# A change to a kernel

A Trainium2 kernel in raw Bass. Each change is traced through the code before it is run; then its result is given, and at the end why.

## The inputs

From the reference program:

~~~python
D_MODEL = 1024
BATCH = 1
SEQ = 256
DEPTH = 2
CHUNK = 64
MEM_LEN = 256
Q_BLOCK = 128
N_MIXERS = 2
DA_HEADS = 6
DA_HEAD_DIM = 64
DA_WIDTH = DA_HEADS * 2 * DA_HEAD_DIM
HG_HEADS = 6
HG_KEY_DIM = 128
HG_VAL_DIM = 128
HG_KEY_WIDTH = HG_HEADS * HG_KEY_DIM
HG_VAL_WIDTH = HG_HEADS * HG_VAL_DIM
MEM_HEADS = 4
MEM_HEAD_DIM = 64
MEM_WIDTH = MEM_HEADS * MEM_HEAD_DIM
MIX_WIDTH = DA_WIDTH + MEM_WIDTH
D_FF_DENSE = 2816
N_EXPERTS = 8
TOP_K = 2
D_FF_EXPERT = 3584
EPS = 1e-6
MASK_VALUE = -1e30
N_A = (DEPTH + 1) // 2
N_B = DEPTH // 2
F32 = jnp.float32
RET_HEADS = 4
RET_DK = 256
RET_DV = 512
RET_CHUNK = 128
MLA_HEADS = 8
MLA_NOPE = 128
MLA_ROPE = 64
MLA_V = 128
MLA_Q_RANK = 256
MLA_KV_RANK = 256
ATTN_Q_BLOCK = 128
MOBA_HEADS = 16
MOBA_DH = D_MODEL // MOBA_HEADS
MOBA_BLOCK = 256
MOBA_TOPK = 3
MOBA_Q_CHUNK = 32
ROPE_THETA = 10000.0
LN_EPS = 1e-5
RMS_EPS = 1e-6
NEG = -1e30
DN_ALPHA = (2.0 * DEPTH) ** 0.25
DN_BETA = (8.0 * DEPTH) ** -0.25
N_ODD = DEPTH // 2
def setup_inputs(seed=0):
    out = dict(first_inputs(seed))
    for name, value in second_inputs(seed + 1).items():
        if name != "x":
            out[name + "_2"] = value
    for name, value in third_inputs(seed + 2).items():
        if name != "x":
            out[name + "_3"] = value
    return out
def setup_inputs(seed=0):
    import zlib
    import numpy as np
    out = dict(_drawn_inputs(seed))
    spreads = {}
    factors = {'a_mem_norm': 8.0,
     'b_out_norm': 3.324,
     'b_mem_norm': 8.0,
     'q_norm_even_2': 8.0,
     'kv_norm_even_2': 8.0,
     'norm_post_3': 2.958,
     'mlstm_conv_b_3': 2.692}
    for name, (base, spread) in spreads.items():
        noise = np.random.default_rng([zlib.crc32(name.encode()), seed]).standard_normal(out[name].shape)
        drawn = base * np.exp(spread * noise) if base else spread * noise
        out[name] = __import__('jax').numpy.asarray(drawn.astype(out[name].dtype))
    for name, factor in factors.items():
        out[name] = (out[name] * factor).astype(out[name].dtype)
    return out
~~~

## The kernel

This version passes the check below. Parts that the changes do not touch are left out, as marked.

~~~python
from contextlib import ExitStack, contextmanager
import numpy as np
import concourse.bass as bass
from concourse import mybir
F32 = mybir.dt.float32
F32R = mybir.dt.float32r
I32 = mybir.dt.int32
U32 = mybir.dt.uint32
ACT = mybir.ActivationFunctionType
ALU = mybir.AluOpType
AX_X = mybir.AxisListType.X
ds = bass.ds
P = 128
S = 256
TT = S // P
D = 1024
DC = D // P
SLOTS = 3
SLOT = 4096
STAGE_SEMS = (range(148, 190), range(190, 232))
NEG = -1e30
# ... lines 22 to 31 left out
    causal = np.where(t[None, :] <= t[:, None], 0.0, NEG)
# ... lines 33 to 42 left out
    sums, masks = [np.where(j > tt, 1.0, 0.0)], []
    for half in (64, 32, 16, 8, 4, 2, 1):
# ... lines 45 to 55 left out
    half = np.zeros((P, P))
# ... lines 57 to 64 left out
    c["freq"] = np.stack([np.repeat(ret[:64], 2), np.repeat(ret[64:], 2), np.tile(ang, 4)], 1)
# ... lines 66 to 68 left out
    c["experts"] = np.tile(np.arange(8.0), (P, 1))
# ... lines 70 to 72 left out
    rows, at = [], {}
    def add(key, name, offset, n):
        at[key] = sum(r[2] for r in rows)
# ... lines 76 to 92 left out
COLUMN_ROWS, COL = column_table()
N_COLS = sum(r[2] for r in COLUMN_ROWS)
class Fields:
    pass
class Order:
    def __init__(self, eng, sem):
        self.eng, self.sem, self.n = eng, sem, 0
    def __call__(self, instruction):
        instruction.then_inc(self.sem, 1)
        self.n += 1
        self.eng.wait_ge(self.sem, self.n)
class Stage:
    def __init__(self, nc, block, stack, sems):
        self.nc, self.block, self.stack, self.sems, self.n = nc, block, stack, sems, 0
    def sem(self, name):
        s = self.stack.enter_context(self.nc.semaphore(name, num=self.sems[self.n]))
        self.n += 1
        return s
@contextmanager
def stage(k, name):
# ... lines 113 to 117 left out
                def _(pool):
                    pool.sem_clear(k.used_sems)
# ... lines 120 to 125 left out
def run(kind, w, c0, src, evict, on="act", count=1, width=512, nk=DC, k0=0, acc=1, n=S, tiles=TT,
        rows=P, loads=None, bias=None, pieces=None, source=None, halves=None):
    half = nk // 2
    def whole(p):
        def part(a, b):
            rows = w[(k0 + a) * P:(k0 + b) * P, :].rearrange("(k p) c -> p k c", p=P)
            cols = c0 + p * width
# ... lines 133 to 137 left out
    r.kind, r.src, r.evict, r.on, r.count, r.width, r.nk = kind, src, evict, on, count, width, nk
    r.kinds = halves or (kind, kind)
    r.acc, r.n, r.tiles, r.rows, r.loads, r.bias = acc, n, tiles, rows, loads or whole, bias
# ... lines 141 to 152 left out
    r.pieces = pieces
# ... lines 154 to 165 left out
class Stream:
    def __init__(self, k):
        self.k = k
        self.jobs = []
# ... lines 170 to 172 left out
        self.at = 0
# ... lines 174 to 182 left out
    def place(self, r, i, j):
        m, per = Fields(), r.per_turn
        m.r, m.j, m.i = r, j, i
        m.p = i * per + j
        m.number = i * per + (r.first + j)
        m.slot = (r.first + j) % SLOTS
        m.uses = i * (per // SLOTS) + (r.first + j) // SLOTS
        group = r.group + j // r.acc
        m.bank, m.before = group % SLOTS, i + group // SLOTS
        m.halves = i * (per * r.parts) + (r.halves + j * r.parts)
        m.pairs = i * (per * (r.parts == 2)) + (r.pairs + j * (r.parts == 2))
        return m
    def load(self, sp, r, i, j):
        m = self.place(r, i, j)
        if nonzero(m.uses):
            sp.wait_ge(self.k.panel_used, m.number - (SLOTS - 1))
        for dst, src in (r.loads(m.p) if r.kind != "experts" else r.expert_loads(i + j // r.per_turn, j % r.per_turn)):
            sp.dma_start(dst(self.k.ring[:, m.slot, :]), src).then_inc(self.k.panel_loaded[m.slot], 16)
    def load_range(self, sp, a, b):
        while a < b:
            r, p = self.flat[a]
            n = min(r.count - p, b - a)
            trips = n // r.per_turn if n >= 2 * r.per_turn and a >= SLOTS else 0
            if trips:
                with sp.Fori(0, trips) as i:
                    for j in range(r.per_turn):
                        self.load(sp, r, i, p + j)
            for m in range(trips * r.per_turn, n):
                self.load(sp, r, 0, p + m)
            a += n
# ... lines 213 to 220 left out
    def round_weights(self, act, m, halves=(0, 1)):
# ... lines 222 to 233 left out
    def rest_of_weights(self, dve, m, halves=(0, 1)):
        k = self.k
        for h in halves[0:m.r.parts]:
            dve.wait_ge(k.hi_ready, m.halves + (h + 1))
            b = h + 2 - m.r.parts
            src = m.r.part_view(k.ring[:, m.slot, :], m.j, h)
            k.nc.vector.tensor_tensor(self.part(k.w_lo, b, m), src, self.part(k.w_hi, b, m).bitcast(F32),
                                      ALU.subtract).then_inc(k.lo_ready, 1)
# ... lines 242 to 244 left out
    def each(self, eng, r, body):
        trips = r.count // SLOTS if r.count >= 2 * SLOTS and r.acc == 1 and r.group >= SLOTS else 0
        if trips:
            with eng.Fori(0, trips) as i:
                for j in range(SLOTS):
                    body(self.place(r, i, j))
        for p in range(trips * SLOTS, r.count):
# ... lines 252 to 261 stand in the diff
    def each_with_next(self, eng, runs, prepare, body, side, evict_first=False):
        for step in side.get(0, ()):
            step()
        self.open_stage(prepare)
        for step in side.get(1, ()):
            step()
        for n, r in enumerate(runs):
            trips = (r.count - 1) // SLOTS if r.count > 2 * SLOTS and r.acc == 1 and r.group >= SLOTS else 0
# ... lines 270 to 288 left out
    def products(self, pe, m, by_chunk=False):
# ... lines 290 to 295 left out
        src = r.source(m.p)
        nk, width = r.part_shape(m.j)
        for h in range(max(r.parts, 1)):
            kind = r.kinds[h]
# ... lines 300 to 307 left out
            for o in range(width // P if kind == "F" else r.tiles):
# ... lines 309 to 322 left out
                for c in range(nk):
                    if by_chunk and h in (0, r.by_rows) and o == 0:
                        pe.wait_ge(self.features_split, first_row + c + 1)
                    if r.pieces and m.j < 2 * r.acc and h in (0, r.by_rows) and o == 0 and (first_row + c) % 4 == 0:
                        pe.wait_ge(self.source_split, 2 * r.pieces(m.j) + min(first_row + c, 4) // 4 + 1)
# ... lines 328 to 343 left out
    def stage(self, name, side=None, extra=(), source=(), features=None, norm=False, heads=None,
              first_turns=0, last_turns=0, spare="six"):
        k, nc, runs = self.k, self.k.nc, self.jobs[self.at]
# ... lines 347 to 349 left out
                eng.wait_ge(k.panel_used, m.number + 1)
                q = m.p if r.acc == 1 else m.j // r.acc
                r.evict(nc, k.ps[:, 2 * m.bank:2 * m.bank + 2, :], q).then_inc(k.group_read[m.bank], 1)
        with stage(k, name) as st:
# ... lines 354 to 365 stand in the diff
                    steps.setdefault(engine, {}).setdefault(0, []).extend(todo[0])
            if source:
                source_high = st.sem("source_high")
                self.source_split = st.sem("source_split")
                for q in range(len(source)):
                    steps.setdefault("act", {}).setdefault(q, []).append(lambda q=q: high_parts(q))
                    steps.setdefault("dve", {}).setdefault(q, []).append(lambda q=q: low_parts(q))
            def quads(q):
                return [(i, slice(4 * i, min(4 * i + 4, source[q][0].shape[1]))) for i in range(2)]
            def high_parts(q):
                values, high, _ = source[q]
                for i, at in quads(q):
                    if at.start < values.shape[1]:
                        nc.scalar.activation(high[:, at, :], values[:, at, :], ACT.Copy).then_inc(source_high, 1)
            def low_parts(q):
                values, high, low = source[q]
                for i, at in quads(q):
                    if at.start < values.shape[1]:
                        nc.vector.wait_ge(source_high, 2 * q + i + 1)
                        nc.vector.tensor_tensor(low[:, at, :], values[:, at, :], high[:, at, :].bitcast(F32),
                                                ALU.subtract).then_inc(self.source_split, 1)
            @st.block.sync
            def _(sp):
                for dst, src in extra:
                    sp.dma_start(dst, src).then_inc(extra_loaded, 16)
                self.ahead(sp)
                if extra:
                    sp.wait_ge(extra_loaded, 16 * len(extra))
                for step in steps.get("sp", ()):
                    step()
# ... lines 396 to 425 left out
            def _(act):
                self.each_with_next(act, runs, lambda m, halves=(0, 1): self.round_weights(act, m, halves),
                                    lambda m: evict(act, m, "act"), steps.get("act", {}))
            @st.block.vector
            def _(dve):
                self.each_with_next(dve, runs, lambda m, halves=(0, 1): self.rest_of_weights(dve, m, halves),
                                    lambda m: evict(dve, m, "dve"), steps.get("dve", {}), evict_first=norm)
            if "pool" in steps:
                @st.block.gpsimd
                def _(pool):
                    for step in steps["pool"]:
                        step()
        self.at += 1
def turn_identity(k, n, bank):
    for _ in range(n):
        k.nc.tensor.transpose(k.ps[:, bank, 0:P], k.ident[:, :], k.ident[:, :])
def to_features(dst, c0=0, func=ACT.Copy, chunks=4, bias=None, scale=1.0):
# ... lines 443 to 453 left out
def to_tokens(dst, f0=0, width=512):
# ... lines 455 to 462 left out
def half_features(dst, func=ACT.Copy, bias=None, scale=1.0):
# ... lines 464 to 476 left out
        at = x[:, :, ds(p * 512, 512)]
# ... lines 478 to 481 left out
def column(k, key, c=0):
    return k.cols[:, COL[key] + c:COL[key] + c + 1]
def features_of(k, st, banks, x, out, gain=None, shift=None):
    nc = k.nc
    turned, high_ready, split = st.sem("turned"), st.sem("high_ready"), st.sem("features_split")
    shifted = st.sem("shifted") if shift else None
    def chunk(c):
        return k.ps[:, banks[c // 2], (c % 2) * S:(c % 2 + 1) * S]
# ... lines 490 to 493 left out
    def turn(c):
# ... lines 495 to 501 left out
    def high(c):
        if shifts_first(c):
# ... lines 504 to 506 left out
            for i in (c, c + 1):
                nc.scalar.activation(chunk(i), chunk(i), ACT.Identity, scale=gain(i), bias=shift(i)).then_inc(shifted, 1)
            nc.scalar.wait_ge(shifted, c // 2 + 2)
            for i in (c, c + 1):
                nc.scalar.activation(out[0][:, i, :], chunk(i), ACT.Copy).then_inc(high_ready, 1)
# ... lines 512 to 515 left out
        else:
            nc.scalar.activation(out[0][:, c, :], chunk(c), ACT.Identity, scale=gain(c),
                                 bias=shift(c) if shift else 0.0).then_inc(high_ready, 1)
    def low(c):
# ... lines 520 to 534 left out
def layer_scales(k, st, halves, w_gain, w_bias, moments=True):
    nc, x = k.nc, k.x
    run_ = k.stream.jobs[k.stream.at][0]
    rows_loaded, halves_summed = st.sem("rows_loaded"), st.sem("halves_summed")
    moments_ready, root_ready, scale_ready = st.sem("moments_ready"), st.sem("root_ready"), st.sem("scale_ready")
# ... lines 540 to 568 left out
    first, last_ = halves[0] + 2, halves[1] + 2
# ... lines 570 to 573 left out
    steps, normed = layer_scales(k, st, halves, w_gain, w_bias)
    squares_summed, rms_ready, rms_scale = st.sem("squares_summed"), st.sem("rms_ready"), st.sem("rms_scale")
    run_ = k.stream.jobs[k.stream.at][0]
    bank = k.stream.place(run_, 0, halves[1]).bank
# ... lines 578 to 602 left out
def scales_of(k, st, eps=1e-6):
    nc = k.nc
    squares_summed, half_ready, root_ready = st.sem("squares_summed"), st.sem("half_ready"), st.sem("root_ready")
    scale_ready = st.sem("scale_ready")
# ... lines 607 to 639 left out
def input_scales(k, st):
    squares, first_half, roots, scales = scales_of(k, st)
    junk = lambda t: k.ps[:, 6 + t, :]
    return {"act": {2: [lambda: squares(0, k.x, junk), lambda: squares(1, k.x, junk)], 3: [roots]},
            "dve": {2: [first_half], 3: [scales]}}
# ... lines 645 to 650 left out
    rows_turned = st.sem("rows_turned")
    steps = scaled_tokens(k, st, x, gain_row)
# ... lines 653 to 669 left out
def normed_features(k, name, x, out, gain=None, shift=None, eps=1e-6, second=None, zeros=None):
    nc = k.nc
    with stage(k, name) as st:
        squares_summed, mean_ready = st.sem("squares_summed"), st.sem("mean_ready")
        root_ready, scaled = st.sem("root_ready"), st.sem("scaled")
        transposed, dve_order = st.sem("transposed"), st.sem("dve_order")
        high_ready = st.sem("high_ready")
        y = k.xn if gain is not None else x
        split = isinstance(out, tuple)
        high = out[0] if split else out
        def chunk(c):
            return k.ps[:, c // 2, (c % 2) * S:(c % 2 + 1) * S]
        if zeros is not None:
            zeroed = st.sem("zeroed")
            @st.block.gpsimd
            def _(pool):
                nc.gpsimd.memset(zeros, 0.0).then_inc(zeroed, 1)
                pool.wait_ge(zeroed, 1)
# ... lines 688 to 735 left out
        def _(pe):
            if gain is not None:
                pe.wait_ge(scaled, TT)
            for c in range(DC):
                for t in range(TT):
                    last = nc.tensor.transpose(k.ps[:, c // 2, (c % 2) * S + t * P:(c % 2) * S + (t + 1) * P],
                                               y[:, t, c * P:(c + 1) * P], k.ident[:, :])
                if c % 2:
                    last.then_inc(transposed, 1)
def feature_norm(k, name, x, heads, per, out, tmp, eps, pieces, center=False, gain=None, one_gain=None, shift=None,
                 gate=None):
# ... lines 747 to 750 left out
        root_ready, dve_order, scaled = st.sem("root_ready"), st.sem("dve_order"), st.sem("scaled")
# ... lines 752 to 758 left out
        def sums(first_bank, p):
            (h0, h1), _ = pieces[p]
            return k.ps[:, first_bank + p % 2, 0:(h1 - h0) * tokens]
# ... lines 762 to 853 left out
def head_steps(k, st, parts, gain, tmp, gate=None):
    nc = k.nc
    x, hi, lo = parts
    rows, pairs = HEADS1 * TT, HEADS1 // 2
# ... lines 858 to 865 left out
    order, pick_ready, spread_ready = st.sem("head_order"), st.sem("pick_ready"), st.sem("spread_ready")
    squared, sums_ready, root_ready = st.sem("squared"), st.sem("head_sums_ready"), st.sem("head_root_ready")
    inverted, scale_spread, gated = st.sem("inverted"), st.sem("scale_spread"), st.sem("gated")
    normed, high_ready, split = st.sem("normed"), st.sem("head_high_ready"), st.sem("heads_split")
# ... lines 870 to 875 left out
    def high():
        for p in range(pairs):
            nc.scalar.wait_ge(normed, p + 1)
            nc.scalar.activation(pair(hi, p), pair(x, p), ACT.Copy).then_inc(high_ready, 1)
    def sums():
        turn_identity(k, 6, 2 * taken[0])
        nc.tensor.wait_ge(pick_ready, 1)
        for h in range(HEADS1):
            nc.tensor.wait_ge(squared, h // 2 + 1)
            for t in range(TT):
                r = TT * h + t
                last = nc.tensor.matmul(k.ps[0:rows, 6, 0:P], pick[:, rows - 1 - r:2 * rows - 1 - r],
                                        tmp[:, h, t * P:(t + 1) * P], start=(r == 0), stop=(r == rows - 1))
        last.then_inc(sums_ready, 1)
# ... lines 890 to 921 left out
    def low(p, last):
        nc.vector.wait_ge(high_ready, 1 if p == pairs else p + 2)
        ins = nc.vector.tensor_tensor(pair(lo, p), pair(x, p), pair(hi, p).bitcast(F32), ALU.subtract)
        if last:
            ins.then_inc(split, 1)
# ... lines 927 to 934 left out
def unit(scores, values, scale=1.0, mask=None, causal=False, n=S, factor=None, floor=False):
    u = Fields()
    u.scores, u.values, u.scale, u.mask, u.n, u.factor, u.floor = scores, values, scale, mask, n, factor, floor
    u.causal = causal
# ... lines 939 to 946 left out
    for g, (us, r0, dv, dst, gate) in enumerate(groups):
# ... lines 948 to 950 left out
    exps = k.xn.rearrange("p t (c n) -> p (t c) n", n=2 * S)
# ... lines 952 to 1118 left out
        f0, half = (c - gu) * 4, rows(c) // 2
# ... lines 1120 to 1127 left out
    r.kind, r.count, r.per_turn, r.acc, r.parts = "experts", experts * per, per, 1, 2
    r.expert_loads, r.part_view = expert_loads, part_view
    r.part_shape = lambda j: (DC, 256) if j % per < gu else (rows(j % per), 512)
    r.gu, r.tiles, r.experts, r.rows = gu, tiles, experts, rows
# ... lines 1132 to 1134 left out
    loaded = [nc.alloc_semaphore(f"ada_loaded{i}") for i in range(3)]
    used, order = st.sem("ada_used"), st.sem("ada_order")
    rows = w["w_ada_3"].rearrange("(k p) c -> p k c", p=P)
# ... lines 1138 to 1160 left out
    nc, stream = k.nc, k.stream
# ... lines 1162 to 1173 left out
        last = isinstance(e, int) and e == r.experts - 1
# ... lines 1175 to 1184 left out
        request, add = beside(st) if beside else (None, None)
        turn, high, low, features_split = features_of(k, st, (4, 5, 6, 7), *features)
# ... lines 1187 to 1189 left out
        def _(sp):
            for dst, src in extra:
                sp.dma_start(dst, src).then_inc(extra_loaded, 16)
            stream.ahead(sp)
            if extra:
                sp.wait_ge(extra_loaded, 16 * len(extra))
        if beside:
            @st.block.gpsimd
            def _(pool):
                for i in range(24):
                    request(i)
# ... lines 1201 to 1303 left out
    r.kind, r.count, r.per_turn, r.acc, r.parts = "routed", EXPERTS * PANELS, PANELS, 1, 2
# ... lines 1305 to 1316 left out
    half = lambda pair_: tuple(x.rearrange("p c (s n) -> p (c s) n", s=2)[:, 0:DC, :] for x in pair_)
    picked_one = (one_tile("picked_one_hi", 14336, 8), one_tile("picked_one_lo", 15360, 8))
    v.picked = {1: (half(k.h), picked_one)}
    both = pair("picked_both", 14336, 16)[:, :, 0:TURNED_ROOM]
# ... lines 1321 to 1341 left out
    v.chosen, v.place, v.at, v.share = (a(20864 + 16 * i, 2, 8) for i in range(4))
    v.counts, v.ranks, v.order_f = (a(20928 + 8 * i, 1, 8)[:, 0, :] for i in range(3))
def routed_experts(k, v, x, final_gain):
    nc, stream = k.nc, k.stream
    r = stream.jobs[stream.at][0]
    first = stream.place(r, 0, 0)
# ... lines 1348 to 1372 left out
    def high(g, h):
        b = buffer(g, h)
        return k.w_hi[:, b, :] if b < 2 else v.w_hi_more[b - 2]
    def low(g, h):
        b = buffer(g, h)
        return k.w_lo[:, b, :] if b < 2 else v.w_lo_more[b - 2]
# ... lines 1379 to 1393 left out
    with stage(k, "experts") as st:
# ... lines 1395 to 1404 left out
        x_complete, squares_summed = st.sem("x_complete"), st.sem("squares_summed")
        root_ready, scale_ready = st.sem("root_ready"), st.sem("scale_ready")
# ... lines 1407 to 1711 left out
        def _(dve):
# ... lines 1713 to 1739 left out
            def sums(e, c):
                parts = ((v.gate_sums[c % 2], gate_summed), (v.up_sums[c % 2], up_summed))
                for i, (out, done) in enumerate(parts):
                    at = turned_banks(c) + 2 * i
                    dve.wait_ge(low_copied, 2 * c + i + 1)
                    nc.vector.tensor_tensor(out, k.ps[:, at:at + 2, 0:TURNED_ROOM], out, ALU.add).then_inc(done, 1)
# ... lines 1746 to 1792 left out
            def normalise():
                dve.wait_ge(root_ready, 1)
                nc.vector.reciprocal(k.stat[:, 2:4], k.stat[:, 2:4]).then_inc(scale_ready, 1)
                dve.wait_ge(scale_ready, 1)
# ... lines 1797 to 1824 left out
            nc.vector.tensor_copy(k.order[:, :], v.order_f).then_inc(order_ready, 1)
# ... lines 1826 to 1879 left out
def load(k, name, pairs):
    with stage(k, name) as st:
        loaded = st.sem("loaded")
        @st.block.sync
        def _(sp):
            for dst, src in pairs:
                sp.dma_start(dst, src).then_inc(loaded, 16)
            sp.wait_ge(loaded, 16 * len(pairs))
LAM_INIT = 0.8 - 0.6 * float(np.exp(-0.3 * 0))
HEADS1 = 6
MEM_HEADS = 4
def plan_block1(k, w):
# ... lines 1892 to 1894 left out
    v.mem_tok, v.lam_in = a(6144, 2, 1024), a(11520, 4, 64)
    v.qk, v.v_tok, v.qm = a(4096, 12), a(7168, 2, 768), a(8704, 2)
    v.alibi, v.work, v.tmp, v.rows = a(9216, 6, S + P), a(12288, 6), a(13312, 6), a(14848, 5, P)
# ... lines 1898 to 1907 left out
    v.mem_pairs = [(k.pair_part("mem_a_hi", 4096, 8), k.pair_part("mem_a_lo", 12288, 8)),
                   (k.pair_part("mem_b_hi", 14336, 8), k.pair_part("mem_b_lo", 16384, 8))]
    v.cat_parts = (v.cat, k.pair_part("cat_hi", 4096, 8), k.pair_part("cat_lo", 2048, 8))
    s = k.stream
    runs = []
# ... lines 1913 to 1927 left out
    s.add([run("F", wb, 0, k.h, to_features(v.q)),
           run("FT", wb, 512, k.h, by_halves(half_features(v.q[:, 4:6, :]), half_tokens(v.fz[:, :, 0:256])),
               halves="FT"),
           run("T", wb, 1024, k.h, to_tokens(v.fz, 256)), run("T", wb, 1536, k.h, to_tokens(v.i_tok)),
# ... lines 1932 to 1934 left out
           run("F", wb, 3072, k.h, to_features(v.qm_b, chunks=2, scale=0.125), width=256)])
    s.add([run("T", w["b_w_out"], 0, v.cat_parts[1:], add_to_residual(k.x), on="dve", count=2, pieces=lambda p: 0)])
    s.add([run("R", w["moe_router"], 0, k.h, router_rows(v.logit_rows), width=EXPERTS, tiles=1)])
    s.add([routed_run(w["moe_w_gate_up"], w["moe_w_down"])])
# ... lines 1939 to 2070 stand in the diff
        r = 64 * (h % 2)
        u = unit([(qm[r:r + 64, h // 2, :], km[r:r + 64, h // 2, :])],
                 lambda b, h=h: vm[:, b, h * 64:(h + 1) * 64])
        groups.append(([u], r, 64, cat[r:r + 64, 6 + h // 2, :], None))
    return groups
def hgrn_gates(k, v):
    nc = k.nc
    with stage(k, "hgrn_gates") as st:
# ... lines 2079 to 2085 left out
        def _(act):
            o = Order(act, act_order)
            nc.scalar.activation(v.k_tok.rearrange("p t n -> p (t n)"), fz, ACT.Sigmoid,
                                 scale=-1.0).then_inc(keys_ready, 1)
            o(nc.scalar.activation(t1, fz, ACT.Abs))
            o(nc.scalar.activation(t1, t1, ACT.Exp, scale=-1.0))
            nc.scalar.activation(t1, t1, ACT.Ln, bias=1.0).then_inc(log_ready, 1)
# ... lines 2093 to 2118 left out
def hgrn_attention(k, v):
    nc = k.nc
    n = HEADS1 * TT
    with stage(k, "hgrn_attention") as st:
# ... lines 2123 to 2175 left out
        def _(act):
# ... lines 2177 to 2179 left out
            for m in range(n):
# ... lines 2181 to 2183 left out
                nc.scalar.activation(v.decays[:, (m % 2) * 8:(m % 2) * 8 + 8, :].rearrange("p l t -> p (l t)"),
                                     k.ps[:, 0:2, :].rearrange("p b n -> p (b n)"),
                                     ACT.Exp).then_inc(exp_done, 1)
# ... lines 2187 to 2190 left out
        def _(dve):
# ... lines 2192 to 2207 left out
            def mask(m):
# ... lines 2209 to 2217 left out
                nc.vector.tensor_reduce(a[:, t, :], scores.rearrange("p (l t) -> p t l", l=8), AX_X,
                                        ALU.add).then_inc(attn_ready, 1)
            decay(0)
            for m in range(n):
                if m + 1 < n:
                    decay(m + 1)
# ... lines 2224 to 2233 stand in the diff
        for m in range(2):
            r = 64 * m
            us.append(unit([(v.qk[r:r + 64, h, :], v.qk[r:r + 64, 6 + h, :])],
                           lambda b, h=h: v.v_tok[:, b, h * P:(h + 1) * P],
                           mask=v.alibi[:, h, :], causal=True, factor=k.neg_lam[:, :] if m else None))
        groups.append((us, 0, P, v.cat[:, h, :], None))
    attention(k, "diff_attention", groups + memory_groups(k, v.qm, v.km[0], v.vm[0], v.cat), v.work)
    s.stage("out_a", heads=lambda st: head_steps(k, st, v.cat_parts, column(k, "a_subln"), v.tmp), side=lambda st: residual_scales(k, st), norm=True, last_turns=36, spare="unused")
    swiglu(k, "dense", k.x, k.h, v.dense_hidden, v.dense_gated, v.dense_raw,
           beside=lambda st: modulation_sums(k, st, w, v),
           features=(k.x, k.h, lambda i: column(k, "dense_norm", i)))
# ... lines 2245 to 2251 left out
    s.stage("router", features=(k.x, k.h, lambda i: column(k, "moe_norm", i)),
            side=lambda st: router_steps(k, st, v, k.x, v.gain_row), extra=[(v.slot_numbers, c["slots"])])
# ... lines 2254 to 2265 left out
def plan_block2(k, w):
# ... lines 2267 to 2303 left out
    s.add([run("T", None, 0, v.cat_parts[0][1:], add_to_residual(k.x, DN_ALPHA), on="dve", count=6, acc=3,
               loads=rows_of_eight(w["w_out_even_2"]), source=lambda p: v.cat_parts[p % 3][1:],
               pieces=lambda p: p % 3)])
# ... lines 2307 to 2311 left out
    s.add([run("T", w["w_out_odd_2"], 0, v.cat2_parts[1:], add_to_residual(k.x, DN_ALPHA), on="dve", count=2,
               pieces=lambda p: 0)])
    return v
def rotation_tables(k, st, w, v):
# ... lines 2316 to 2327 left out
    def request():
        nc.scalar.dma_start(k.pos[:, :], w["positions_2"].flatten().partition_broadcast(P)).then_inc(positions_loaded, 16)
# ... lines 2330 to 2353 left out
def rotation(k, st, pieces, partner, cos, sin, turned, first, tables_ready=None):
    nc = k.nc
    j = cos.shape[1]
    runs = k.stream.jobs[k.stream.at]
    flat = [(r, p) for r in runs for p in range(r.count)]
    turned_ready, turned_used, rotated = st.sem("turned_ready"), st.sem("turned_used"), st.sem("rotated")
    def turn(i):
# ... lines 2361 to 2370 left out
    def rotate_(i):
# ... lines 2372 to 2382 left out
        banks = k.ps[:, 6:8, :].rearrange("p b (h n) -> p (b h) n", h=2)[:, 0:n, :]
# ... lines 2384 to 2404 left out
    def prepare():
        nc.vector.tensor_scalar(ones, k.ones[:, :], 1.0 / (2 * P), None, ALU.mult).then_inc(ones_ready, 1)
    def squares():
        nc.scalar.activation(v.qm_squares, v.mq_mkv, ACT.Square).then_inc(squared, 1)
    def sums():
        nc.tensor.wait_ge(ones_ready, 1)
        nc.tensor.wait_ge(squared, 1)
        for h in range(2):
            for g in range(2):
                last = nc.tensor.matmul(k.ps[:, 6, h * S:(h + 1) * S], ones, v.qm_squares[:, 2 * h + g, :],
                                        start=(g == 0), stop=(g == 1))
        last.then_inc(sums_ready, 1)
# ... lines 2417 to 2442 left out
    def prepare():
        nc.vector.tensor_scalar(k.ones_n[:, :], k.ones[:, :], 1.0 / (4 * P), None, ALU.mult).then_inc(ones_ready, 1)
# ... lines 2445 to 2448 left out
    def sums(h):
        if h == 0:
            nc.tensor.wait_ge(ones_ready, 1)
        else:
            nc.tensor.wait_ge(centred, h)
        total(head(v.cat, h), 7).then_inc(sums_ready, 1)
# ... lines 2455 to 2543 left out
        def _(dve):
            for h in range(RET_HEADS):
                dve.wait_ge(scores_ready, h + 1)
                if h >= 2:
                    dve.wait_ge(out_ready, h - 1)
                nc.vector.tensor_tensor(v.weights[:, 2 * (h % 2):2 * (h % 2) + 2, :],
                                        k.ps[:, h % 2, :].rearrange("p (b n) -> p b n", b=2),
                                        v.decay[:, 2 * h:2 * h + 2, :], ALU.mult).then_inc(decayed, 1)
        @st.block.scalar
        def _(act):
            for h in range(RET_HEADS):
                act.wait_ge(out_ready, h + 1)
                nc.scalar.activation(v.cat[:, 4 * h:4 * h + 4, :].rearrange("p c n -> p (c n)"),
                                     k.ps[:, 4 + 2 * (h % 2):6 + 2 * (h % 2), :].rearrange("p b n -> p (b n)"),
                                     ACT.Copy).then_inc(out_read, 1)
# ... lines 2559 to 2583 left out
LSTM_HEADS, QK_CONV, CONF_K = 4, 4, 31
# ... lines 2585 to 2716 left out
    def sums():
        nc.tensor.wait_ge(lf_ready, 1)
        nc.tensor.matmul(k.ps[:, 6, 0:4], k.upper[:, :], lf[:, 0:4], start=True, stop=True)
        nc.tensor.matmul(k.ps[:, 6, 4:8], k.ones[:, :], lf[:, 0:4], start=True, stop=False)
        nc.tensor.matmul(k.ps[:, 6, 4:8], k.upper[:, :], lf[:, 4:8], start=False, stop=True).then_inc(sums_ready, 1)
# ... lines 2722 to 2865 left out
    def prepare():
        nc.vector.tensor_scalar(k.ones_n[:, :], k.ones[:, :], 1.0 / (per * P), None, ALU.mult).then_inc(ones_ready, 1)
    n.prepare = prepare
    def sums():
        nc.tensor.wait_ge(ones_ready, 1)
        total(x, 6).then_inc(sums_ready, 1)
# ... lines 2872 to 2990 left out
        def _(dve):
            dve.wait_ge(turned, 1)
            nc.vector.tensor_copy(v.hidden.rearrange("p c n -> p (c n)"),
                                  k.ps[:, 2, 0:8 * N_CMP]).then_inc(hidden_ready, 1)
            dve.wait_ge(ready, 1)
            nc.vector.tensor_copy(v.kc[:, 0, :], k.ps[:, 0, 0:2 * N_CMP])
            dve.wait_ge(ready, 2)
            nc.vector.tensor_copy(v.vc[0:N_CMP, :, :].rearrange("p g n -> p (g n)"), k.ps[0:N_CMP, 1, 0:2 * P])
# ... lines 2999 to 3027 left out
def gated_end(k, st, v, out):
    nc = k.nc
    steps = gate_gains(k, st, v)
    squares_summed, mean_ready, root_ready = st.sem("squares_summed"), st.sem("mean_ready"), st.sem("root_ready")
    gained, scale_ready, x_done = st.sem("gained"), st.sem("scale_ready"), st.sem("x_done")
# ... lines 3033 to 3039 left out
    def squares(half):
        evicted(nc.scalar, half)
        if half:
            nc.scalar.wait_ge(squares_summed, TT)
        for t in range(TT):
            nc.scalar.activation(k.ps[:, 2 * free + t, :], v.o_tok[:, t, half * 512:(half + 1) * 512], ACT.Square,
                                 accum_out=k.stat[:, 2 * half + t:2 * half + t + 1]).then_inc(squares_summed, 1)
    def gain(half):
        evicted(nc.vector, half)
        at = slice(half * 512, (half + 1) * 512)
        nc.vector.wait_ge(k.gains_ready, 1)
        for t in range(TT):
            nc.vector.tensor_tensor(v.o_gained[:, t, at], v.o_tok[:, t, at], k.rows[:, 0, at],
                                    ALU.mult).then_inc(gained, 1)
    def mean():
        nc.vector.wait_ge(squares_summed, 2 * TT)
        nc.vector.tensor_tensor(k.stat[:, 4:6], k.stat[:, 0:2], k.stat[:, 2:4], ALU.add).then_inc(mean_ready, 1)
    def root():
        nc.scalar.wait_ge(mean_ready, 1)
        nc.scalar.activation(k.stat[:, 6:8], k.stat[:, 4:6], ACT.Sqrt, scale=1.0 / D,
                             bias=k.eps(1e-6)).then_inc(root_ready, 1)
    def finish():
        nc.vector.wait_ge(root_ready, 1)
        nc.vector.reciprocal(k.stat[:, 6:8], k.stat[:, 6:8]).then_inc(scale_ready, 1)
        nc.vector.wait_ge(scale_ready, 1)
# ... lines 3065 to 3075 left out
def block3(k, w, c, v, out):
    s = k.stream
    s.stage("in_lstm", last_turns=14, spare="third", features=(k.x, k.h, lambda i: k.c_cols[:, 16 + i:17 + i], lambda i: k.c_cols[:, 8 + i:9 + i]),
            side=lambda st: qk_conv(k, st, v))
# ... lines 3080 to 3087 left out
    cmp_mask = k.cmp_mask[:, :].rearrange("p (t n) -> p t n", t=TT)
# ... lines 3089 to 3103 left out
def build(nc, w, c, out, parts=(1, 2, 3)):
# ... lines 3105 to 3139 left out
    k.panel_used = nc.alloc_semaphore("panel_used")
    k.panel_loaded = [nc.alloc_semaphore(f"panel_loaded{i}") for i in range(SLOTS)]
    k.hi_ready, k.lo_ready = nc.alloc_semaphore("hi_ready"), nc.alloc_semaphore("lo_ready")
    k.first_half_used = nc.alloc_semaphore("first_half_used")
    k.group_read = [nc.alloc_semaphore(f"group_read{i}") for i in range(SLOTS)]
# ... lines 3145 to 3176 left out
def kernel(**inputs):
    import concourse.bacc as bacc
    from concourse.bass_utils import run_bass_kernel_spmd
    nc = bacc.Bacc("TRN2", target_bir_lowering=False, num_devices=1)
    arrays, w, c = {}, {}, {}
    for name, a in inputs.items():
        if name == "b_lb_logits":
            continue
# ... lines 3185 to 3190 stand in the diff
    out = nc.dram_tensor("out", [S, D], F32, kind="ExternalOutput").ap()
    build(nc, w, c, out)
    r = run_bass_kernel_spmd(nc, [arrays], core_ids=[0])
    return r.results[0]["out"].reshape(1, S, D)
~~~

## The check

Each version is built for the chip and then run in the instruction-level simulator with its race detector on. The run must end, and the outputs must be finite and agree with the reference within bounds. A version can fail by a data race, a semaphore race, a deadlock, NaN or inf, wrong values, a read of memory that it has not written, or a refusal by the build. The simulator fills memory that was never written with NaN and refuses most reads of bytes that still belong to an earlier tile. The race detector takes semaphore waits and drains, with what follows from them, as order. Queue order serves between TensorE's matmuls and transposes, except in the row-tile case below; on another engine it does not order a compute instruction's write after an earlier compute instruction's read, whatever the distance. It also counts as data races, when nothing orders them, two engines on one PSUM bank and 32-partition quadrant, reads included; two matmuls from different row tiles of one tiling mode into one bank and quadrant; and two Pool instructions in which different Q7 cores both read or both write the same 16 partitions, the cores being counted from each operand's start partition. A wait on an engine's compute instruction covers its earlier compute instructions. Most reads of SBUF or PSUM bytes last written under another tensor's name are refused, padding included.

## Change 1, to the kernel above

~~~diff
--- before.py
+++ after.py
@@ -252,10 +252,12 @@
             body(self.place(r, 0, p))
     def begins_early(self, i):
         return 0 < i < len(self.jobs) and self.jobs[i][0].parts == 2 and self.jobs[i][0].kind != "routed"
+    def feature_banks(self):
+        first = self.place(self.jobs[self.at][0], 0, 0).bank
+        return [2 * ((first + 1 + i // 2) % SLOTS) + i % 2 for i in range(4)]
     def open_stage(self, prepare):
-        if self.at == 0:
-            return
-        prepare(self.place(self.jobs[self.at][0], 0, 0), (1,) if self.begins_early(self.at) else (0, 1))
+        early = self.at == 0 or self.begins_early(self.at)
+        prepare(self.place(self.jobs[self.at][0], 0, 0), (1,) if early else (0, 1))
     def first_of_next(self, prepare):
         if self.begins_early(self.at + 1):
             prepare(self.place(self.jobs[self.at + 1][0], 0, 0), (0,))
@@ -354,12 +356,14 @@
             extra_loaded = st.sem("extra_loaded") if extra else None
             steps = side(st) if side else {}
             if features:
-                first = self.place(runs[0], 0, 0).bank
-                banks = [2 * ((first + 1 + i // 2) % SLOTS) + i % 2 for i in range(4)]
-                turn, high, low, self.features_split = features_of(k, st, banks, *features)
+                turn, high, low, self.features_split = features_of(k, st, self.feature_banks(), *features)
+                first_panel = self.place(runs[0], 0, 0)
                 for c in range(DC):
                     steps.setdefault("act", {}).setdefault(0, []).append(lambda c=c: high(c))
                     steps.setdefault("dve", {}).setdefault(0, []).append(lambda c=c: low(c))
+                    if self.at == 0 and c == DC // 2 - 1:
+                        steps["act"][0].append(lambda: self.round_weights(nc.scalar, first_panel, (0,)))
+                        steps["dve"][0].append(lambda: self.rest_of_weights(nc.vector, first_panel, (0,)))
             if heads:
                 head_work, self.source_split = heads(st)
                 for engine, todo in head_work.items():
@@ -1939,132 +1943,86 @@
     return v
 def setup(k, w, c, v):
     nc = k.nc
-    small = [(k.ones, "ones"), (k.upper, "upper"), (k.causal, "causal"),
-             (k.pair_rot, "pair_rot"), (k.half_rot, "half_rot"), (k.freq, "freq"), (k.cmp_mask, "cmp_mask"),
-             (k.experts, "experts")]
-    pieces, r = [], 0
-    for name, offset, n in COLUMN_ROWS:
-        done = 0
-        while done < n:
-            m = min(n - done, P - r % P)
-            src = w[name].flatten()[offset + done * P:offset + (done + m) * P].rearrange("(n d) -> n d", d=P)
-            pieces.append((v.rows[r % P:r % P + m, r // P, :], src))
-            r += m
-            done += m
-    lam = v.lam_in
-    (high_a, low_a), (high_b, low_b) = v.mem_pairs
-    gain_a, gain_b = (lambda i: column(k, "a_mem_norm", i)), (lambda i: column(k, "b_mem_norm", i))
-    first_panel = k.stream.place(k.stream.jobs[0][0], 0, 0)
     with stage(k, "setup") as st:
-        mem_loaded, ident_loaded, loaded = st.sem("mem_loaded"), st.sem("ident_loaded"), st.sem("loaded")
-        rows_loaded, rows_by_sp, lam_loaded = st.sem("rows_loaded"), st.sem("rows_by_sp"), st.sem("lam_loaded")
-        zeroed, order, columns_ready = st.sem("zeroed"), st.sem("order"), st.sem("columns_ready")
-        rows_turned, mem_turned = st.sem("rows_turned"), st.sem("mem_turned")
-        lam_sums, lam_exps = st.sem("lam_sums"), st.sem("lam_exps")
-        mean_ready, root_ready, mem_scaled = st.sem("mean_ready"), st.sem("root_ready"), st.sem("mem_scaled")
-        mem_high, chunk_read = st.sem("mem_high"), st.sem("chunk_read")
-        more_rows_loaded = nc.alloc_semaphore("more_rows_loaded")
-        def chunk(c):
-            return k.ps[:, c, 0:S]
+        mem_loaded, ident_loaded, columns_loaded = st.sem("mem_loaded"), st.sem("ident_loaded"), st.sem("columns_loaded")
+        lam_loaded, zeroed, tables_warm = st.sem("lam_loaded"), st.sem("zeroed"), st.sem("tables_warm")
+        squares_summed, root_ready, scale_ready = st.sem("squares_summed"), st.sem("root_ready"), st.sem("scale_ready")
+        k.x_loaded = nc.alloc_semaphore("x_loaded")
         @st.block.sync
         def _(sp):
-            sp.dma_start(v.mem_tok, w["mem"].rearrange("(t p) d -> p t d", p=P)).then_inc(mem_loaded, 16)
-            sp.dma_start(k.ident[:, :], c["ident"]).then_inc(ident_loaded, 16)
-            sp.wait_ge(zeroed, 1)
-            for dst, src in pieces[2::3]:
-                sp.dma_start(dst, src).then_inc(rows_by_sp, 16)
-            sp.dma_start(k.x[:, :, :], w["x"].rearrange("(t p) d -> p t d", p=P)).then_inc(loaded, 16)
-            for dst, name in small:
-                sp.dma_start(dst[:, :], c[name]).then_inc(loaded, 16)
-            k.stream.load_range(sp, 0, SLOTS)
-            sp.wait_ge(loaded, 16 * (1 + len(small)))
+            for t in range(TT):
+                sp.dma_start(v.mem_tok[:, t, :], w["mem"][t * P:(t + 1) * P, :]).then_inc(mem_loaded, 16)
+            k.stream.load_range(sp, 0, 1)
+            sp.dma_start(k.x[:, :, :], w["x"].rearrange("(t p) d -> p t d", p=P)).then_inc(k.x_loaded, 16)
+            k.stream.load_range(sp, 1, SLOTS)
         @st.block.scalar
         def _(act):
+            act.dma_start(k.ident[:, :], c["ident"]).then_inc(ident_loaded, 16)
+            act.dma_start(k.cols[:, 0:N_COLS], w["columns"]).then_inc(columns_loaded, 16)
             for i, name in enumerate(("a_lam_q1", "a_lam_k1", "a_lam_q2", "a_lam_k2")):
-                act.dma_start(lam[:, i, :], w[name].flatten().partition_broadcast(P)).then_inc(lam_loaded, 16)
+                act.dma_start(v.lam_in[:, i, :], w[name].flatten().partition_broadcast(P)).then_inc(lam_loaded, 16)
             act.wait_ge(zeroed, 1)
-            for dst, src in pieces[0::3]:
-                act.dma_start(dst, src).then_inc(rows_loaded, 16)
-            act.wait_ge(lam_sums, 1)
-            nc.scalar.activation(k.small[:, 2:4], k.small[:, 0:2], ACT.Exp).then_inc(lam_exps, 1)
-            act.wait_ge(mean_ready, 1)
-            nc.scalar.activation(k.stat[:, 4:6], k.stat[:, 2:4], ACT.Sqrt).then_inc(root_ready, 1)
-            act.wait_ge(columns_ready, 1)
-            for c in range(DC):
-                act.wait_ge(mem_turned, c + 1)
-                nc.scalar.activation(high_a[:, c, :], chunk(c), ACT.Identity, scale=gain_a(c)).then_inc(mem_high, 1)
-                nc.scalar.activation(high_b[:, c, :], chunk(c), ACT.Identity, scale=gain_b(c)).then_inc(mem_high, 1)
-            k.stream.round_weights(act, first_panel)
-        @st.block.gpsimd
-        def _(pool):
-            pool.wait_ge(zeroed, 1)
-            for dst, src in pieces[1::3]:
-                pool.dma_start(dst, src).then_inc(more_rows_loaded, 16)
-        @st.block.tensor
-        def _(pe):
-            pe.wait_ge(ident_loaded, 16)
-            pe.wait_ge(rows_by_sp, 16 * len(pieces[2::3]))
-            pe.wait_ge(rows_loaded, 16 * len(pieces[0::3]))
-            pe.wait_ge(more_rows_loaded, 16 * len(pieces[1::3]))
-            for i in range(5):
-                last = nc.tensor.transpose(k.ps[:, 6 + i // 4, (i % 4) * P:(i % 4 + 1) * P], v.rows[:, i, :],
-                                           k.ident[:, :])
-            last.then_inc(rows_turned, 1)
-            pe.wait_ge(mem_scaled, TT)
-            for c in range(DC):
-                if c == 6:
-                    pe.wait_ge(columns_ready, 1)
-                for t in range(TT):
-                    last = nc.tensor.transpose(chunk(c)[:, t * P:(t + 1) * P], k.xn[:, t, c * P:(c + 1) * P],
-                                               k.ident[:, :])
-                last.then_inc(mem_turned, 1)
-            pe.wait_ge(chunk_read, 1)
-            turn_identity(k, 54, 0)
+            nc.scalar.activation(k.small[:, 8:9], k.small[:, 9:10], ACT.Sqrt).then_inc(tables_warm, 1)
+            for t in range(TT):
+                act.wait_ge(mem_loaded, 16 * TT)
+                nc.scalar.activation(k.ps[:, 2 * t:2 * t + 2, :].rearrange("p b n -> p (b n)"), v.mem_tok[:, t, :],
+                                     ACT.Square, accum_out=k.stat[:, t:t + 1]).then_inc(squares_summed, 1)
+            act.wait_ge(squares_summed, TT)
+            nc.scalar.activation(k.stat[:, 4:6], k.stat[:, 0:2], ACT.Sqrt, scale=1.0 / D,
+                                 bias=k.eps(1e-6)).then_inc(root_ready, 1)
+            act.wait_ge(lam_loaded, 64)
         @st.block.vector
         def _(dve):
-            o = Order(dve, order)
-            nc.vector.memset(v.rows[:, 4, :], 0.0).then_inc(zeroed, 1)
-            o(nc.vector.memset(k.eps_cols[:, 0:1], 1e-6))
-            o(nc.vector.memset(k.eps_cols[:, 1:2], 1e-5))
-            o(nc.vector.memset(k.ones_row[:, :], 1.0))
-            o(nc.vector.memset(k.small[:, :], 0.0))
-            dve.wait_ge(lam_loaded, 64)
-            for i in range(2):
-                o(nc.vector.tensor_tensor(lam[:, 2 * i, :], lam[:, 2 * i, :], lam[:, 2 * i + 1, :], ALU.mult))
-                o(nc.vector.tensor_reduce(k.small[:, i:i + 1], lam[:, 2 * i, :], AX_X, ALU.add))
-            nc.vector.memset(k.small[:, 4:5], 0.0).then_inc(lam_sums, 1)
-            dve.wait_ge(mem_loaded, 16)
+            nc.vector.memset(k.eps_cols[:, 0:1], 1e-6)
+            nc.vector.memset(k.eps_cols[:, 1:2], 1e-5)
+            nc.vector.memset(k.ones_row[:, :], 1.0)
+            nc.vector.memset(k.small[:, :], 0.0).then_inc(zeroed, 1)
+            dve.wait_ge(columns_loaded, 16)
+            at = COL["a_subln"]
+            nc.vector.tensor_scalar(k.cols[:, at:at + 1], k.cols[:, at:at + 1], 1.0 - LAM_INIT, None, ALU.mult)
+            dve.wait_ge(ident_loaded, 16)
+            dve.wait_ge(root_ready, 1)
+            nc.vector.reciprocal(k.stat[:, 6:8], k.stat[:, 4:6]).then_inc(scale_ready, 1)
+            dve.wait_ge(scale_ready, 1)
             for t in range(TT):
-                for half in range(2):
-                    o(nc.vector.bn_stats(k.half_stats[:, t, half, :], v.mem_tok[:, t, half * 512:(half + 1) * 512]))
-            for t in range(TT):
-                o(nc.vector.bn_aggr(k.moments[:, t, :], k.half_stats[:, t, :, :].rearrange("p h n -> p (h n)")))
-            mean, variance = k.moments[:, :, 0], k.moments[:, :, 1]
-            o(nc.vector.tensor_tensor(mean, mean, mean, ALU.mult))
-            nc.vector.scalar_tensor_tensor(k.stat[:, 2:4], mean, 1e-6, variance, ALU.add, ALU.add).then_inc(mean_ready, 1)
-            dve.wait_ge(lam_exps, 1)
-            o(nc.vector.tensor_tensor(k.neg_lam[:, 0:1], k.small[:, 3:4], k.small[:, 2:3], ALU.subtract))
-            o(nc.vector.tensor_scalar(k.neg_lam[:, 0:1], k.neg_lam[:, 0:1], LAM_INIT, None, ALU.subtract))
-            o(nc.vector.tensor_copy(k.neg_lam[:, 1:2], k.neg_lam[:, 0:1]))
-            dve.wait_ge(root_ready, 1)
-            o(nc.vector.reciprocal(k.stat[:, 6:8], k.stat[:, 4:6]))
-            for t in range(TT):
-                nc.vector.tensor_scalar(k.xn[:, t, :], v.mem_tok[:, t, :], k.stat[:, 6 + t:7 + t], None,
-                                        ALU.mult).then_inc(mem_scaled, 1)
-            dve.wait_ge(rows_turned, 1)
-            nc.vector.tensor_copy(k.cols[:, 0:512], k.ps[:, 6, :])
-            o(nc.vector.tensor_copy(k.cols[:, 512:640], k.ps[:, 7, 0:P]))
-            at = COL["a_subln"]
-            nc.vector.tensor_scalar(k.cols[:, at:at + 1], k.cols[:, at:at + 1], 1.0 - LAM_INIT, None,
-                                    ALU.mult).then_inc(columns_ready, 1)
-            dve.wait_ge(columns_ready, 1)
-            for c in range(DC):
-                dve.wait_ge(mem_high, 2 * c + 2)
-                nc.vector.scalar_tensor_tensor(low_a[:, c, :], chunk(c), gain_a(c), high_a[:, c, :].bitcast(F32),
-                                               ALU.mult, ALU.subtract)
-                nc.vector.scalar_tensor_tensor(low_b[:, c, :], chunk(c), gain_b(c), high_b[:, c, :].bitcast(F32),
-                                               ALU.mult, ALU.subtract).then_inc(chunk_read, 1)
-            k.stream.rest_of_weights(dve, first_panel)
+                nc.vector.tensor_scalar(k.diag[:, t, :], k.ident[:, :], k.stat[:, 6 + t:7 + t], None, ALU.mult)
+def second_memory_steps(k, st, v, banks):
+    nc = k.nc
+    high_ready, b_split = st.sem("b_high_ready"), st.sem("b_split")
+    high_b, low_b = v.mem_pairs[1]
+    gain = lambda c: column(k, "b_mem_norm", c)
+    chunk = lambda c: k.ps[:, banks[c // 2], (c % 2) * S:(c % 2 + 1) * S]
+    def high():
+        for c in range(DC):
+            nc.scalar.activation(high_b[:, c, :], chunk(c), ACT.Identity, scale=gain(c)).then_inc(high_ready, 1)
+    def low():
+        for c in range(DC):
+            nc.vector.wait_ge(high_ready, c + 1)
+            nc.vector.scalar_tensor_tensor(low_b[:, c, :], chunk(c), gain(c), high_b[:, c, :].bitcast(F32), ALU.mult,
+                                           ALU.subtract).then_inc(b_split, 1)
+    steps = input_scales(k, st)
+    steps["act"][1], steps["dve"][1] = [high], [low]
+    steps["act"][2].insert(0, lambda: nc.scalar.wait_ge(k.x_loaded, 16))
+    steps["pe"] = {2: [lambda: nc.tensor.wait_ge(b_split, DC)]}
+    return steps
+def lam_steps(k, st, v):
+    nc, lam = k.nc, v.lam_in
+    order, lam_sums, lam_exps = st.sem("lam_order"), st.sem("lam_sums"), st.sem("lam_exps")
+    o = Order(nc.vector, order)
+    def sums():
+        for i in range(2):
+            o(nc.vector.tensor_tensor(lam[:, 2 * i, :], lam[:, 2 * i, :], lam[:, 2 * i + 1, :], ALU.mult))
+            o(nc.vector.tensor_reduce(k.small[:, i:i + 1], lam[:, 2 * i, :], AX_X, ALU.add))
+        nc.vector.memset(k.small[:, 4:5], 0.0).then_inc(lam_sums, 1)
+    def exps():
+        nc.scalar.wait_ge(lam_sums, 1)
+        nc.scalar.activation(k.small[:, 2:4], k.small[:, 0:2], ACT.Exp).then_inc(lam_exps, 1)
+    def difference():
+        nc.vector.wait_ge(lam_exps, 1)
+        o(nc.vector.tensor_tensor(k.neg_lam[:, 0:1], k.small[:, 3:4], k.small[:, 2:3], ALU.subtract))
+        o(nc.vector.tensor_scalar(k.neg_lam[:, 0:1], k.neg_lam[:, 0:1], LAM_INIT, None, ALU.subtract))
+        nc.vector.tensor_copy(k.neg_lam[:, 1:2], k.neg_lam[:, 0:1])
+    return {"act": {5: [exps]}, "dve": {3: [sums], 6: [difference]}}
 def memory_groups(k, qm, km, vm, cat):
     groups = []
     for h in range(MEM_HEADS):
@@ -2224,10 +2182,14 @@
                 mask(m)
 def block1(k, w, c, v):
     nc, s = k.nc, k.stream
+    constants = [(k.ones, "ones"), (k.upper, "upper"), (k.causal, "causal"), (k.pair_rot, "pair_rot"),
+                 (k.half_rot, "half_rot"), (k.freq, "freq"), (k.cmp_mask, "cmp_mask"), (k.experts, "experts")]
     s.stage("mem_kv", extra=[(v.alibi.rearrange("p c n -> p (c n)"), c["alibi"]),
-                             (k.c_cols[:, 0:8], w["c_3"].flatten().rearrange("(k p) -> p k", p=P))],
-            side=lambda st: input_scales(k, st))
-    s.stage("in_a", features=(k.x, k.h, lambda i: column(k, "a_norm_mix", i)))
+                             (k.c_cols[:, 0:8], w["c_3"].flatten().rearrange("(k p) -> p k", p=P))]
+            + [(dst[:, :], c[name]) for dst, name in constants],
+            side=lambda st: second_memory_steps(k, st, v, s.feature_banks()),
+            features=(v.mem_tok, v.mem_pairs[0], lambda i: column(k, "a_mem_norm", i)))
+    s.stage("in_a", features=(k.x, k.h, lambda i: column(k, "a_norm_mix", i)), side=lambda st: lam_steps(k, st, v))
     groups = []
     for h in range(HEADS1):
         us = []
@@ -3185,6 +3147,10 @@
         a = laid_out(name, a)
         arrays[f"in_{name}"] = a
         w[name] = nc.dram_tensor(f"in_{name}", a.shape, mybir.dt.from_np(a.dtype), kind="ExternalInput").ap()
+    columns = np.concatenate([np.ascontiguousarray(inputs[name]).reshape(-1)[offset:offset + n * P].reshape(n, P)
+                              for name, offset, n in COLUMN_ROWS])
+    arrays["in_columns"] = np.ascontiguousarray(columns.T)
+    w["columns"] = nc.dram_tensor("in_columns", [P, N_COLS], F32, kind="ExternalInput").ap()
     for name, a in constant_arrays().items():
         arrays[f"const_{name}"] = a
         c[name] = nc.dram_tensor(f"const_{name}", a.shape, F32, kind="ExternalInput").ap()
~~~

### Trace

1. The hunks in order.
   - `feature_banks`, `open_stage`: factor out the bank list; at job 0 only half 1 of the first panel is prepared there.
   - `stage`: half 0 of panel 0 is rounded (ACT) and split (DVE) after feature chunk 3 when `self.at == 0`.
   - `setup`: loses the row transposes, the lambda sums and both memory splits. It gains a `columns` DMA, squares into PSUM banks 0 to 3, and `k.diag`.
   - `second_memory_steps`: new ACT and DVE reads of the feature banks, writing `high_b` and `low_b`; semaphores `b_high_ready` and `b_split`; the `x_loaded` wait.
   - `lam_steps`: lambda work moved to in_a, on `lam_in`, `small` and `neg_lam`.
   - `block1`: constants become extras of mem_kv; mem_kv gains features; in_a gains a side.
   - `kernel`: host-made `columns`, shape [128, N_COLS].

2. Bank list at job 0. `first` is the bank of group 0, which is 0. For i = 0..3, `2 * ((first + 1 + i // 2) % SLOTS) + i % 2` gives 2, 3, 4, 5. Panel 0 accumulates in banks 0 and 1, panel 1 in banks 2 and 3. Eight chunks of 256 fp32 fill four 2 KiB banks, two chunks per bank: chunks 0 and 1 in bank 2, chunks 6 and 7 in bank 5.

3. Is panel 0 prepared exactly once? Half 0 runs inside step 0 with `(0,)` and half 1 in `open_stage` with `(1,)`. `halves[0:m.r.parts]` yields each half once when parts is 2. `hi_ready` then rises in the order that `m.halves + (h + 1)` expects. The line setting `parts` for this run is left out. With two parts the counts meet.

4. Setup on ACT. `mem_loaded` receives two DMAs, and the wait is `16 * TT` = 32, the full total, so no partial count can satisfy it. `small` and the eps columns are written by DVE before `zeroed`, whose increment sits on the last of the four memsets, and ACT waits for it. The squares write banks 0,1 and then 2,3, each from ACT alone. `squares_summed` reaches 2 before the root reads `stat[:, 0:2]`. This part is ordered.

5. Setup on DVE. `columns_loaded` at 16 precedes the in-place `a_subln` scaling. `ident_loaded` and `scale_ready` precede the writes of `k.diag`. `root_ready` precedes the reciprocal. The DVE read-after-write on `stat[:, 6:8]` is covered by the `scale_ready` wait, as the Trainium skill requires on that engine. The removed pool and PE blocks take their row waits with them, and no reader of `v.rows` remains in the printed new code.

6. Who waits for x? SP no longer does, and `x_loaded` is allocated outside the stage semaphores. In mem_kv, `steps["act"][2].insert(0, ...wait_ge(k.x_loaded, 16))` stands ahead of both squares of `k.x`. Later stages come after that ACT wait. `lam_loaded` at 64 is awaited by ACT at the end of setup, so `lam_in` is complete before in_a. Its arena offsets, 11520 to 11776, lie past alibi (9216 to 11520) and before work (12288).

7. lam_steps. Each product, reduction and difference goes through `Order`, which waits after every instruction. `lam_sums` follows the reductions, and ACT exponentiates `small[:, 0:2]` into `small[:, 2:4]` behind it. The difference then waits for `lam_exps`. The lines mapping step indices 3, 5 and 6 to panels are left out; 2560 columns at 512 each make five panels, and with the two opening steps that would reach index 6. No cycle is visible among the printed waits.

8. second_memory_steps on ACT: `for c in range(DC): nc.scalar.activation(high_b[:, c, :], chunk(c), ...).then_inc(high_ready, 1)`. No wait stands inside the loop. On DVE: `nc.vector.wait_ge(high_ready, c + 1)`, then a `scalar_tensor_tensor` reads `chunk(c)`. Operands are legal: one PSUM tensor input, one SBUF tensor, and an SBUF pointer scalar.

9. Can the two engines be on one bank at once? First trip: ACT reads chunk 0, `ps[:, 2, 0:256]`, and raises `high_ready` to 1. DVE is then released and reads `ps[:, 2, 0:256]`. ACT's next instruction reads chunk 1, `ps[:, 2, 256:512]`: the same bank 2, all four quadrants. For these two reads to be ordered, either DVE must wait for `high_ready` 2 or ACT must wait for `b_split` 1. DVE waits only for 1, and `b_split` is awaited only by PE. Middle trip: after `high_ready` 5, DVE reads chunk 4 in bank 4 while ACT reads chunk 5 in bank 4. Last pair: at 7, DVE reads chunk 6 in bank 5 beside ACT on chunk 7. For odd c the wait covers both reads of that bank.

10. Could the collision rule spare two reads of disjoint columns? The Trainium skill's PSUM page says that ScalarE and VectorE must not touch one bank and quadrant together, reads against reads and disjoint columns included. The check's detector counts such pairs as data races. The former setup had `chunk(c)` as `k.ps[:, c, 0:S]`, one bank per chunk, and DVE waited for `mem_high` at 2c + 2, after both ACT reads of that bank. The packing two to a bank with a per-chunk wait is new.

11. A second exposure at the start of `high`: ACT reads bank 2 at step 1, while DVE may still be in its step 0 `low` reads of the first memory pair in the same banks. No printed ACT line waits for `features_split`. The bodies of `low` and `round_weights` are left out, so this stays possible only.

12. PE against the second reads: panel 1 writes banks 2 and 3, and `steps["pe"] = {2: [... wait_ge(b_split, DC)]}` is meant to hold it. Where step 2 falls on PE is left out. This adds nothing certain.

13. The pair in step 9 exists on every schedule, four times, with no wait or drain between its members, and needs no hidden line. Deadlock, unwritten reads and wrong values find no support in the printed lines. The forecast is a data race reported in mem_kv: the VectorE low read of an even chunk against the ScalarE high read of the next chunk in the same PSUM bank.

Verdict before the run: it fails with a data race (chance of passing: 6 in 100).

### Result

The version failed with a data race.

~~~text
PsumBankConflict: PSUM bank conflict (core 0): Activation READ(ps) and the earlier DVE READ(ps) both use PSUM bank 2, partitions 0-31, and nothing orders them: the earlier instruction is DVE instruction #10 and engine Activation is only synchronized with DVE instructions through #8.
Prior Instruction I-446 : DVE TensorScalarPtr wait:S[high_ready]>=2 out=[dt.float32r@mem_a_lo_65_set+256:[[2048, 128], [1, 256]]] in=[dt.float32@ps_set+1280:[[4096, 128], [1, 256]], dt.float32@cols_set+9:[[640, 128], [1, 1]], dt.float32@mem_a_hi_64_set+256:[[2048, 128], [1, 256]]] op0=AluOpType.mult reverse0=False op1=AluOpType.subtract reverse1=False apply_transpose=False is_tensor_scalar_addr=False is_scalar_tensor_tensor=True is_tensor_tensor_scan=False negate_second_output=False  update:S[features_split]++1
Current Instruction I-409 : ACT Activation out=[dt.float32r@mem_b_hi_66_set:[[2048, 128], [1, 256]]] in=[dt.float32@ps_set+1024:[[4096, 128], [1, 256]], 0, dt.float32@cols_set+24:[[640, 128], [1, 1]], 0] func=ActivationFunctionType.Identity  update:S[b_high_ready]++1
~~~

## Trying a fix

Step 11: offset 1280 is chunk 1, read by DVE for `mem_a_lo` with `features_split`++1; offset 1024 is chunk 0, read by ACT for `mem_b_hi`. ACT must await `features_split` per bank. Step 9's separate overlap needs `b_high_ready` (local `high_ready`) awaited per pair.

~~~diff
--- before.py
+++ after.py
@@ -1995,8 +1995,10 @@
     def high():
         for c in range(DC):
+            if c % 2 == 0:
+                nc.scalar.wait_ge(k.stream.features_split, c + 2)
             nc.scalar.activation(high_b[:, c, :], chunk(c), ACT.Identity, scale=gain(c)).then_inc(high_ready, 1)
     def low():
         for c in range(DC):
-            nc.vector.wait_ge(high_ready, c + 1)
+            nc.vector.wait_ge(high_ready, 2 * (c // 2) + 2)
             nc.vector.scalar_tensor_tensor(low_b[:, c, :], chunk(c), gain(c), high_b[:, c, :].bitcast(F32), ALU.mult,
                                            ALU.subtract).then_inc(b_split, 1)
~~~

Waits for 2, 4, 6 and 8 on `features_split` put both first low reads of each bank before ACT's second reads; the paired `high_ready` counts put both ACT reads before DVE's. Both totals are 8, and step 0 and the first panel's halves precede the waits on both engines, so no cycle appears. The left-out placement of PE step 2, which guards banks 2 and 3 against panel 1, remains the main risk. Chance of passing: 77 in 100.

The patched version passed the check.

The run confirms that the patched version passes the check; it was not run on a chip. The waits cure the reported fault and give up only same-bank overlap: ScalarE's second read waits for VectorE's first-pass reads, and VectorE's for both ScalarE reads. No run tested either hunk alone, so the `high_ready` hunk rests on step 9's reading. The `features_split` total of 8 and PE step 2's place rested on left-out lines.

## Why change 1 failed

The rule that decides the case is in the message and on the Trainium skill's PSUM page: two engines on one bank and quadrant collide, reads included. The former setup had a bank per chunk and made both ScalarE reads before VectorE's, with no second pass. That page reports wrong data and status 1004 for overlapping ScalarE and VectorE reads, so a chip is exposed too whenever they overlap in time.

The trace in hindsight. The reported pair is the one in step 11, which was left as "possible only"; the last step instead predicted "the VectorE low read of an even chunk against the ScalarE high read of the next chunk". The kind of failure was right, the pair ranked first was not. Step 9's pair is still real by the code, and the patched version orders it, but no run shows it alone.

Step 13 misses in its forecast of which pair is reported: the check met the first-pass read against the second pass first. Its sentence that the pair in step 9 exists on every schedule holds, and so does the count of four (chunks 0, 2, 4, 6). Steps 3, 7, 11 and 12 rested on left-out lines; the patched version shows no failure there in the simulator.

To carry over. When two engines use one PSUM bank and quadrant, reads and disjoint columns included, check that a wait orders every such pair one way or the other, between passes as well as within one. Count the accesses by bank and quadrant, not by chunk.
